# A change to a kernel

A Trainium2 kernel in Tile. Each change is traced through the code before it is run; then its result is given, and at the end why.

## The inputs

From the reference program:

~~~python
D_MODEL = 4096
BATCH = 1
SEQ = 256
DEPTH = 1
D_MIX = D_MODEL
D_GLA = D_MIX // 2
D_S5 = D_MIX - D_GLA
GLA_HEADS = 4
GLA_DK_TOTAL = D_GLA // 2
GLA_DK = GLA_DK_TOTAL // GLA_HEADS
GLA_DV = D_GLA // GLA_HEADS
GLA_GATE_RANK = 16
GLA_GATE_TAU = 16.0
GLA_CHUNK = 64
S5_GROUP = 16
S5_GROUPS = D_S5 // S5_GROUP
S5_STATE = 64
S5_DT_MIN = 1e-3
S5_DT_MAX = 1e-1
DEEPNORM_ALPHA = (2.0 * DEPTH) ** 0.25
DEEPNORM_BETA = (8.0 * DEPTH) ** -0.25
NORM_EPS = 1e-5
SPLIT_IDX = (
    GLA_DK_TOTAL,
    2 * GLA_DK_TOTAL,
    2 * GLA_DK_TOTAL + D_GLA,
    2 * GLA_DK_TOTAL + D_GLA + GLA_GATE_RANK,
    2 * GLA_DK_TOTAL + 2 * D_GLA + GLA_GATE_RANK,
    2 * GLA_DK_TOTAL + 2 * D_GLA + GLA_GATE_RANK + D_S5,
)
D_IN = 2 * GLA_DK_TOTAL + 2 * D_GLA + GLA_GATE_RANK + 2 * D_S5
kernel_name = 'hymba_gla_s5_deepnorm_adaln'
_first_inputs = setup_inputs
_narrow_inputs = setup_inputs
~~~

The reference program's inputs, by name, type and shape:

~~~text
x: float32 [1, 256, 4096]
c: float32 [1, 4096]
w_ada: float32 [1, 4096, 12288]
b_ada: float32 [1, 12288]
w_in: float32 [1, 4096, 10256]
w_gla_gate: float32 [1, 16, 1024]
b_gla_gate: float32 [1, 1024]
gla_norm_g: float32 [1, 512]
s5_lambda_re: float32 [1, 128, 64]
s5_lambda_im: float32 [1, 128, 64]
s5_log_dt: float32 [1, 128]
s5_b_re: float32 [1, 128, 64, 16]
s5_b_im: float32 [1, 128, 64, 16]
s5_c_re: float32 [1, 128, 16, 64]
s5_c_im: float32 [1, 128, 16, 64]
s5_d: float32 [1, 2048]
w_glu: float32 [1, 2048, 2048]
b_glu: float32 [1, 2048]
w_out: float32 [1, 4096, 4096]
ln_g: float32 [1, 4096]
ln_b: float32 [1, 4096]
~~~

## The kernel

This version passes the check below.

~~~python
import math
from contextlib import ExitStack, contextmanager
import numpy as np
import concourse.bass as bass
import concourse.tile as tile
from concourse import mybir
from concourse._compat import with_exitstack
F32 = mybir.dt.float32
F32R = mybir.dt.float32r
I32 = mybir.dt.int32
U32 = mybir.dt.uint32
AF = mybir.ActivationFunctionType
ALU = mybir.AluOpType
PSUM = bass.MemoryType.PSUM
P = 128
D = 4096
SEQ = 256
NH = 4
CH = 64
NCH = SEQ // CH
TAU = 16.0
DK_SCALE = 256 ** -0.5
DV = 512
EPS = 1e-5
ALPHA = 2.0 ** 0.25
NPAIR = 64
NB = 4
SPS, RAWS, HIS, LOS, T0 = 20, 6, 3, 3, 5
LATE, BG_LATE = 60, 100
ADA_LEAD = 1
RATES = (1.3, 0.85)
GATE_RATES = (1.2, 0.2, 0.7, 0.6, 0.6)
PAIRED = (6, 7, 7, 7, 7, 8, 7)
KINDS = (
    [("zs", i) for i in range(4)]
    + [("u", i) for i in range(4)]
    + [("qk", 0), ("va", 0), ("vb", 0), ("zg", 0)]
    + [c for h in range(1, 4) for c in (("qk", h), ("v", h), ("zg", h))]
)
WIDTHS = {"va": 256, "vb": 272}
FIRST_V = KINDS.index(("vb", 0))
S5_AT = KINDS.index(("qk", 0))
TAGS = {"rows": ("gr", 1), "x": ("s2", 4), "ta": ("s2", 4), "w1": ("s2", 4), "lam": ("s2", 4), "bc": ("s1", 2), "sc1": ("s0", 2), "sc2": ("s0", 2)}
COL0 = {"v": 2048, "zg": 4112, "u": 6160, "zs": 8208}
class Emit:
    def __init__(self, tc, ctx, io):
        self.tc, self.nc, self.io = tc, tc.nc, io
        pool = lambda name, bufs, **k: ctx.enter_context(tc.tile_pool(name=name, bufs=bufs, **k))
        self.cp = pool("cp", 1)
        self.sp = pool("sp", SPS)
        self.bp = pool("bp", 1)
        self.rp = pool("rp", RAWS)
        self.wp = pool("wp", HIS)
        self.tp = pool("tp", 1)
        self.dp = pool("dp", 1, space=bass.MemoryType.DRAM)
        self.mm = pool("mm", 2, space=PSUM)
        self.px = pool("px", 2, space=PSUM)
        self.pz = pool("pz", 2, space=PSUM)
        self.n = 0
    def nm(self, s):
        self.n += 1
        return f"{s}_{self.n}"
    def slot(self, shape, dt=F32, name="s"):
        return self.sp.tile(shape, dt, tag="s4", name=self.nm(name))
    def raw(self, shape, src):
        t = self.rp.tile(shape, F32, tag="raw", name=self.nm("raw"))
        self.nc.sync.dma_start(out=t, in_=src)
        return t
    def banks(self):
        return self.mm.tile([P, 2, 512], F32, tag="mm", name=self.nm("mm"))
    def xbank(self, shape=(P, 512)):
        return self.px.tile(list(shape), F32, tag="px", name=self.nm("px"))
    def zbank(self, shape=(P, 512)):
        return self.pz.tile(list(shape), F32, tag="pz", name=self.nm("pz"))
    def tmp(self, shape, tag):
        n = int(np.prod(shape[1:]))
        slot, bufs = TAGS.get(tag) or (("g2", 4) if n > 64 else ("t0", T0))
        return self.tp.tile(list(shape), F32, tag=slot, name=self.nm(tag), bufs=bufs)
    @contextmanager
    def later(self, n):
        self.tc.cur_priority = self.tc.cur_priority + n
        yield
        self.tc.cur_priority = self.tc.cur_priority - n
    def split(self, src):
        nc = self.nc
        hi = self.wp.tile(list(src.shape), F32R, tag="hi", name=self.nm("hi"))
        lo = self.wp.tile(list(src.shape), F32R, tag="lo", name=self.nm("lo"), bufs=LOS)
        nc.scalar.copy(out=hi, in_=src)
        nc.vector.tensor_tensor(out=lo, in0=src, in1=hi.bitcast(F32), op=ALU.subtract)
        return hi, lo
    def consts(self):
        nc, cp, io = self.nc, self.cp, self.io
        def load(name, shape, src):
            t = cp.tile(shape, F32, name=name)
            nc.sync.dma_start(out=t, in_=src)
            return t
        self.ct = load("ct", [P, 32], io["c_col"])
        self.silu_c = cp.tile([P, 32], F32, name="silu_c")
        nc.scalar.activation(out=self.silu_c, in_=self.ct, func=AF.Silu)
        self.ones = cp.tile([P, 1], F32, name="ones")
        nc.vector.memset(self.ones, 1.0)
        self.bada = load("bada", [P, 2, 32], io["b_ada_ss"])
        self.bglu = load("bglu", [P, 16], io["b_glu"])
        self.bgate = load("bgate", [P, 8], io["b_gla_gate"])
        self.ident = load("ident", [P, P], io["ident"])
        self.eye4 = load("eye4", [P, 32], io["eye4"])
        self.causal = load("causal", [P, P], io["causal"])
        self.smask = load("smask", [P, SEQ], io["smask"])
        self.dcol = load("dcol", [32, 64], io["s5_d"])
        self.gg = load("gg", [P, DV // P], io["gla_norm_g"])
    def ada_sums(self, piece):
        nc = self.nc
        self.rows = rows = self.tmp([P, 1024], "rows")
        for kt in range(32):
            t = self.raw([P, 1024], self.io["ada"][piece, kt])
            c = self.silu_c[:, kt : kt + 1]
            if kt == 0:
                nc.vector.tensor_scalar(out=rows, in0=t, scalar1=c, scalar2=None, op0=ALU.mult)
            else:
                nc.vector.scalar_tensor_tensor(out=rows, in0=t, scalar=c, in1=rows, op0=ALU.mult, op1=ALU.add)
            yield
    def ada_steps(self, unit):
        nc, io = self.nc, self.io
        xs = [self.tmp([P, 2, SEQ], "x") for _ in range(2)]
        for i in range(2):
            nc.gpsimd.dma_start(out=xs[i], in_=io["xT"][:, unit * 4 + 2 * i : unit * 4 + 2 * i + 2, :])
        yield from self.ada_sums(unit)
        ps = self.xbank([P, 2, 4, 64])[:, :, :, 0]
        for s in range(2):
            for kt in range(4):
                nc.tensor.matmul(ps[:, s, kt : kt + 1], lhsT=self.rows[:, 512 * s + kt * P : 512 * s + kt * P + P],
                                 rhs=self.ones[:, 0:1], start=True, stop=True)
        m1 = self.tmp([P, 2, 4], "m1")
        nc.vector.tensor_tensor(out=m1, in0=ps, in1=self.bada[:, :, unit * 4 : unit * 4 + 4], op=ALU.add)
        nc.vector.tensor_scalar(out=m1[:, 1], in0=m1[:, 1], scalar1=1.0, scalar2=None, op0=ALU.add)
        hi = self.slot([P, 4, SEQ], F32R, "hhi")
        lo = self.slot([P, 4, SEQ], F32R, "hlo")
        for kt in range(4):
            x = xs[kt // 2][:, kt % 2]
            nc.scalar.activation(out=x, in_=x, func=AF.Identity, scale=m1[:, 1, kt : kt + 1], bias=m1[:, 0, kt : kt + 1])
            nc.scalar.copy(out=hi[:, kt], in_=x)
            nc.vector.tensor_tensor(out=lo[:, kt], in0=x, in1=hi[:, kt].bitcast(F32), op=ALU.subtract)
        self.h[unit] = (hi, lo)
        yield
    def alloc_acc(self):
        acc = lambda name, n: [self.slot([P, 2, 512], name=name) for _ in range(n)]
        zsu = self.bp.tile([P, 8, 2, 512], F32, tag="b32", name="zsu")
        self.acc = {"qk": acc("qk", NH), "v": acc("v", NH), "zg": acc("zg", NH),
                    "zs": [zsu[:, i] for i in range(4)], "u": [zsu[:, 4 + i] for i in range(4)]}
        self.glr = self.cp.tile([P, 2, 16], F32, name="glr")
        self.glrt = self.cp.tile([16, SEQ], F32, name="glrt")
        self.zsd = self.dp.tile([P, 16, SEQ], F32, tag="zsd", name="zsd")
    def win_chunk(self, idx, units, first, last):
        nc, io = self.nc, self.io
        kind, i = KINDS[idx]
        w = WIDTHS.get(kind, 512)
        ps = self.banks()
        for n, unit in enumerate(units):
            hhi, hlo = self.h[unit]
            for half in range(2):
                src = io[f"w_{kind}"][2 * unit + half] if kind in WIDTHS else io["w_in"][idx - 2 * (idx > FIRST_V), 2 * unit + half]
                whi, wlo = self.split(self.raw([P, 2, w], src))
                todo = [(m, kt, t, r) for ts in (((hhi, whi), (hlo, whi)), ((hhi, wlo),)) for m in range(2) for kt in range(2) for t, r in ts]
                begun, left = set(), [t[0] for t in todo]
                for m, kt, t, r in todo:
                    left.remove(m)
                    st = n + half == 0 and m not in begun
                    en = n == len(units) - 1 and half == 1 and m not in left
                    begun.add(m)
                    nc.tensor.matmul(ps[:, m, 0:w], lhsT=t[:, 2 * half + kt, m * P : m * P + P], rhs=r[:, kt], start=st, stop=en)
        if kind == "va":
            parts = [(self.acc["v"][0][:, :, 0:256], ps[:, :, 0:256])]
        elif kind == "vb":
            parts = [(self.acc["v"][0][:, :, 256:512], ps[:, :, 0:256]), (self.glr, ps[:, :, 256:272])]
        else:
            parts = [(self.acc[kind][i], ps)]
        for d, p in parts:
            if first:
                nc.scalar.copy(out=d, in_=p)
            else:
                nc.vector.tensor_tensor(out=d, in0=p, in1=d, op=ALU.add)
        if not last:
            return
        dst = parts[0][0]
        if kind == "zg":
            nc.scalar.activation(out=dst, in_=dst, func=AF.Silu)
        if kind == "zs":
            for half in range(2):
                st = self.tmp([P, 2, SEQ], "zst")
                nc.scalar.activation(out=st, in_=self.turned(dst, 2 * half), func=AF.Silu)
                nc.gpsimd.dma_start(out=self.zsd[:, 4 * i + 2 * half : 4 * i + 2 * half + 2], in_=st)
        if kind == "u":
            self.s5_u4(i)
        if kind == "vb":
            tp = self.xbank()[0:16, 0:SEQ]
            for m in range(2):
                nc.tensor.transpose(out=tp[:, m * P : m * P + P], in_=self.glr[:, m], identity=self.ident)
            nc.scalar.copy(out=self.glrt, in_=tp)
    def turned(self, src, t0):
        tp = self.xbank([P, 2, SEQ])
        for t in range(2):
            for m in range(2):
                self.nc.tensor.transpose(out=tp[:, t, m * P : m * P + P], in_=src[:, m, (t0 + t) * P : (t0 + t + 1) * P], identity=self.ident)
        return tp
    def exp_exact(self, out, x, t):
        v = self.nc.vector
        C = 12582912.0
        xc, n, r, p, b = t
        v.tensor_scalar(out=xc, in0=x, scalar1=-170.0, scalar2=170.0, op0=ALU.max, op1=ALU.min)
        v.tensor_scalar(out=n, in0=xc, scalar1=math.log2(math.e), scalar2=C, op0=ALU.mult, op1=ALU.add)
        v.tensor_scalar(out=n, in0=n, scalar1=-C, scalar2=None, op0=ALU.add)
        v.scalar_tensor_tensor(out=r, in0=n, scalar=-0.693359375, in1=xc, op0=ALU.mult, op1=ALU.add)
        v.scalar_tensor_tensor(out=r, in0=n, scalar=2.12194440e-4, in1=r, op0=ALU.mult, op1=ALU.add)
        v.tensor_scalar(out=p, in0=r, scalar1=1.0 / 5040, scalar2=None, op0=ALU.mult)
        for k in (720, 120, 24, 6, 2, 1):
            v.scalar_tensor_tensor(out=p, in0=p, scalar=1.0 / k, in1=r, op0=ALU.add, op1=ALU.mult)
        v.tensor_scalar(out=p, in0=p, scalar1=1.0, scalar2=None, op0=ALU.add)
        for _ in range(2):
            v.tensor_scalar(out=xc, in0=n, scalar1=-126.0, scalar2=127.0, op0=ALU.max, op1=ALU.min)
            v.tensor_tensor(out=n, in0=n, in1=xc, op=ALU.subtract)
            v.tensor_scalar(out=xc, in0=xc, scalar1=127.0, scalar2=8388608.0, op0=ALU.add, op1=ALU.mult)
            v.tensor_copy(out=b, in_=xc)
            v.tensor_tensor(out=p, in0=p, in1=b.bitcast(F32), op=ALU.mult)
        v.tensor_copy(out=out, in_=p)
    def sincos(self, sin, cos, z, t):
        v = self.nc.vector
        C = 12582912.0
        k, r, r2, s, c, m, a, b = t
        v.tensor_scalar(out=k, in0=z, scalar1=2.0 / math.pi, scalar2=C, op0=ALU.mult, op1=ALU.add)
        v.tensor_scalar(out=k, in0=k, scalar1=-C, scalar2=None, op0=ALU.add)
        v.scalar_tensor_tensor(out=r, in0=k, scalar=-1.5703125, in1=z, op0=ALU.mult, op1=ALU.add)
        v.scalar_tensor_tensor(out=r, in0=k, scalar=-4.837512969970703125e-4, in1=r, op0=ALU.mult, op1=ALU.add)
        v.scalar_tensor_tensor(out=r, in0=k, scalar=-7.54978995489188216e-8, in1=r, op0=ALU.mult, op1=ALU.add)
        v.tensor_tensor(out=r2, in0=r, in1=r, op=ALU.mult)
        v.tensor_scalar(out=s, in0=r2, scalar1=-1.9515295891e-4, scalar2=8.3321608736e-3, op0=ALU.mult, op1=ALU.add)
        v.tensor_tensor(out=s, in0=s, in1=r2, op=ALU.mult)
        v.scalar_tensor_tensor(out=s, in0=s, scalar=-1.6666654611e-1, in1=r2, op0=ALU.add, op1=ALU.mult)
        v.tensor_tensor(out=s, in0=s, in1=r, op=ALU.mult)
        v.tensor_tensor(out=s, in0=s, in1=r, op=ALU.add)
        v.tensor_scalar(out=c, in0=r2, scalar1=2.443315711809948e-5, scalar2=-1.388731625493765e-3, op0=ALU.mult, op1=ALU.add)
        v.tensor_tensor(out=c, in0=c, in1=r2, op=ALU.mult)
        v.scalar_tensor_tensor(out=c, in0=c, scalar=4.166664568298827e-2, in1=r2, op0=ALU.add, op1=ALU.mult)
        v.scalar_tensor_tensor(out=c, in0=c, scalar=-0.5, in1=r2, op0=ALU.add, op1=ALU.mult)
        v.tensor_scalar(out=c, in0=c, scalar1=1.0, scalar2=None, op0=ALU.add)
        v.tensor_scalar(out=m, in0=k, scalar1=0.25, scalar2=C, op0=ALU.mult, op1=ALU.add)
        v.tensor_scalar(out=m, in0=m, scalar1=-C, scalar2=None, op0=ALU.add)
        v.scalar_tensor_tensor(out=m, in0=m, scalar=-4.0, in1=k, op0=ALU.mult, op1=ALU.add)
        v.tensor_tensor(out=a, in0=m, in1=m, op=ALU.mult)
        v.tensor_scalar(out=a, in0=a, scalar1=1.0, scalar2=None, op0=ALU.is_equal)
        v.tensor_scalar(out=b, in0=a, scalar1=-1.0, scalar2=1.0, op0=ALU.mult, op1=ALU.add)
        v.tensor_tensor(out=r, in0=a, in1=c, op=ALU.mult)
        v.tensor_tensor(out=r2, in0=b, in1=s, op=ALU.mult)
        v.tensor_tensor(out=r, in0=r, in1=r2, op=ALU.add)
        v.tensor_scalar(out=k, in0=m, scalar1=-0.5, scalar2=None, op0=ALU.is_lt)
        v.scalar_tensor_tensor(out=k, in0=m, scalar=1.5, in1=k, op0=ALU.is_gt, op1=ALU.add)
        v.tensor_scalar(out=k, in0=k, scalar1=-2.0, scalar2=1.0, op0=ALU.mult, op1=ALU.add)
        v.tensor_tensor(out=sin, in0=r, in1=k, op=ALU.mult)
        v.tensor_tensor(out=r, in0=a, in1=s, op=ALU.mult)
        v.tensor_tensor(out=r2, in0=b, in1=c, op=ALU.mult)
        v.tensor_tensor(out=r, in0=r, in1=r2, op=ALU.add)
        v.tensor_scalar(out=k, in0=m, scalar1=0.5, scalar2=None, op0=ALU.is_gt)
        v.scalar_tensor_tensor(out=k, in0=m, scalar=-1.5, in1=k, op0=ALU.is_lt, op1=ALU.add)
        v.tensor_scalar(out=k, in0=k, scalar1=-2.0, scalar2=1.0, op0=ALU.mult, op1=ALU.add)
        v.tensor_tensor(out=cos, in0=r, in1=k, op=ALU.mult)
    def cmul(self, out, a, b, t):
        v = self.nc.vector
        v.tensor_tensor(out=t, in0=a[:, 0:1].broadcast_to([P, 2, 64]), in1=b, op=ALU.mult)
        v.tensor_tensor(out=out, in0=a[:, 1:2].broadcast_to([P, 2, 64]), in1=b[:, ::-1], op=ALU.mult)
        v.tensor_tensor(out=out[:, 0], in0=t[:, 0], in1=out[:, 0], op=ALU.subtract)
        v.tensor_tensor(out=out[:, 1], in0=t[:, 1], in1=out[:, 1], op=ALU.add)
    def s5_params(self):
        nc, cp = self.nc, self.cp
        v = nc.vector
        lam = self.tmp([P, 3, 64], "lam")
        nc.gpsimd.dma_start(out=lam, in_=self.io["s5_lam"])
        sc = self.slot([P, 13, 64], name="s5scratch")
        ib = sc[:, 12].bitcast(I32)
        lr, li, ld = lam[:, 0], lam[:, 1], lam[:, 2]
        s = [sc[:, i] for i in range(12)]
        dt, zr, zi, mag = s[0], s[1], s[2], s[3]
        self.exp_exact(dt, ld, (s[4], s[5], s[6], s[7], ib))
        v.tensor_tensor(out=zr, in0=lr, in1=dt, op=ALU.mult)
        v.tensor_tensor(out=zi, in0=li, in1=dt, op=ALU.mult)
        self.exp_exact(mag, zr, (s[4], s[5], s[6], s[7], ib))
        self.pw = cp.tile([P, 3, 4, 64], F32, name="pw")
        self.af = cp.tile([P, 3, 4, 64], F32, name="af")
        self.a4 = cp.tile([P, 2, 2, 64], F32, name="a4")
        pw, af, a4 = self.pw, self.af, self.a4
        sn, cs = s[0], s[1]
        self.sincos(sn, cs, zi, s[4:12])
        a = sc[:, 10:12]
        v.tensor_tensor(out=a[:, 0], in0=mag, in1=cs, op=ALU.mult)
        v.tensor_tensor(out=a[:, 1], in0=mag, in1=sn, op=ALU.mult)
        den, nr, t, w = s[2], s[3], s[4], s[5]
        ni = a[:, 1]
        v.tensor_tensor(out=den, in0=lr, in1=lr, op=ALU.mult)
        v.tensor_tensor(out=t, in0=li, in1=li, op=ALU.mult)
        v.tensor_tensor(out=den, in0=den, in1=t, op=ALU.add)
        v.reciprocal(out=den, in_=den)
        v.tensor_scalar(out=nr, in0=a[:, 0], scalar1=-1.0, scalar2=None, op0=ALU.add)
        f = af[:, 0:2, 0]
        v.tensor_tensor(out=t, in0=nr, in1=lr, op=ALU.mult)
        v.tensor_tensor(out=w, in0=ni, in1=li, op=ALU.mult)
        v.tensor_tensor(out=t, in0=t, in1=w, op=ALU.add)
        v.tensor_tensor(out=f[:, 0], in0=t, in1=den, op=ALU.mult)
        v.tensor_tensor(out=t, in0=ni, in1=lr, op=ALU.mult)
        v.tensor_tensor(out=w, in0=nr, in1=li, op=ALU.mult)
        v.tensor_tensor(out=t, in0=t, in1=w, op=ALU.subtract)
        v.tensor_tensor(out=f[:, 1], in0=t, in1=den, op=ALU.mult)
        t2 = sc[:, 6:8]
        for k in range(1, 4):
            self.cmul(af[:, 0:2, k], a, af[:, 0:2, k - 1], t2)
        v.tensor_copy(out=pw[:, 1:3, 3], in_=a)
        for k in range(2, -1, -1):
            self.cmul(pw[:, 1:3, k], a, pw[:, 1:3, k + 1], t2)
        for o, i in ((pw[:, 0], pw[:, 2]), (af[:, 1], af[:, 1]), (af[:, 2], af[:, 0])):
            v.tensor_scalar(out=o, in0=i, scalar1=-1.0, scalar2=None, op0=ALU.mult)
        p4 = pw[:, 1:3, 0]
        for i in range(2):
            v.tensor_copy(out=a4[:, 0, i], in_=p4[:, 0])
        v.tensor_scalar(out=a4[:, 1, 0], in0=p4[:, 1], scalar1=-1.0, scalar2=None, op0=ALU.mult)
        v.tensor_copy(out=a4[:, 1, 1], in_=p4[:, 1])
        self.pad = [cp.tile([P, NB, 2, 4, 2, 16], F32, name=f"pad{i}") for i in range(2)]
        self.w0 = [cp.tile([P, NB, P], F32, name=f"w0_{i}") for i in range(2)]
        for t in self.pad + self.w0:
            nc.gpsimd.memset(t, 0.0)
    def pad_products(self, pad, src, co, m, on_act=False):
        nc = self.nc
        sh = [P, NB, 8, 16]
        ts = []
        for part, m in enumerate((m, 1 - m)):
            t = self.tmp(sh, "ta")
            c = co[:, m : m + 2].rearrange("p r k n -> p n (r k)").unsqueeze(3).broadcast_to(sh)
            nc.vector.tensor_tensor(out=t, in0=src[:, :, part, :].unsqueeze(2).broadcast_to(sh), in1=c, op=ALU.mult)
            ts.append(t.rearrange("p n r h -> p (n r) h"))
        if on_act:
            nc.vector.tensor_tensor(out=ts[0], in0=ts[0], in1=ts[1], op=ALU.add)
        for g in range(2):
            sl = slice(64 * g, 64 * g + 64)
            o = pad[sl, :, :, :, g, :].rearrange("p n r k h -> p (n r k) h")
            if on_act:
                nc.scalar.copy(out=o, in_=ts[0][sl])
            else:
                nc.vector.tensor_tensor(out=o, in0=ts[0][sl], in1=ts[1][sl], op=ALU.add)
    def s5_u4(self, i):
        nc = self.nc
        self.u4.append(self.slot([P, 16, 64], name="u4"))
        for half in range(2):
            uv = self.turned(self.acc["u"][i], 2 * half).rearrange("p t (c j) -> p t j c", j=4)
            for a in range(4):
                for j in range(4):
                    nc.scalar.copy(out=self.u4[i][32 * j : 32 * j + 32, 8 * half + a : 8 * half + 8 : 4, :], in_=uv[32 * a : 32 * a + 32, :, j, :])
    def s5_load(self, src):
        t = self.tmp([P, NB, src.shape[2], 16], "bc")
        self.nc.gpsimd.dma_start(out=t, in_=src)
        return t
    def s5_inputs(self):
        nc = self.nc
        flat = "p k g h -> p (k g h)"
        e = self.bp.tile([P, 162, 2, 32], F32, tag="b32", name="e")
        self.e, self.bcols = [e[:, 1:65], e[:, 98:162]], e[:, 65:97]
        nc.gpsimd.memset(e[:, 0:98:97], 0.0)
        self.moved = [e[:, 0:97], e[:, 65:161]]
        scans = [self.s5_scan(0), self.s5_scan(1)]
        self.scans = scans
        nb = NPAIR // NB
        scan = lambda b, n: drive(scans[0], n) if b >= 8 else None
        loads = {b: self.s5_load(self.io["s5_b"][b]) for b in range(2)}
        prep = lambda b: self.pad_products(self.pad[b % 2], loads.pop(b), self.pw[:, :, :, b * NB : (b + 1) * NB], 1, True)
        prep(0)
        for b in range(nb):
            pad, w1s = self.pad[b % 2], []
            for n2 in range(NB // 2):
                tps = self.zbank([P, 2, 2, P])
                for m in range(2):
                    for ri in range(2):
                        nc.tensor.transpose(out=tps[:, m, ri], in_=pad[:, 2 * n2 + m, ri].rearrange(flat), identity=self.ident)
                w1s.append(self.tmp([P, 2, 2, P], "w1"))
                nc.scalar.copy(out=w1s[-1], in_=tps)
                if n2 == 0 and b + 1 < nb:
                    prep(b + 1)
                    if b + 2 < nb:
                        loads[b + 2] = self.s5_load(self.io["s5_b"][b + 2])
                scan(b, 3)
                yield
            eps = self.zbank([P, 2, 64, NB])
            for n in range(NB):
                pr = b * NB + n
                for ri in range(2):
                    nc.tensor.matmul(eps[:, ri, :, n], lhsT=w1s[n // 2][:, n % 2, ri], rhs=self.u4[pr // 16][:, pr % 16, :],
                                     start=True, stop=True)
            n0 = b * NB % 32
            nc.scalar.copy(out=self.e[b // 8][:, :, :, n0 : n0 + NB].rearrange("p c r n -> p r c n"), in_=eps)
            scan(b, 2)
            yield
    def s5_scan(self, h):
        v, e = self.nc.vector, self.e[h]
        a = self.a4[:, :, :, 32 * h : 32 * h + 32]
        for c in range(1, 64):
            t1 = self.tmp([P, 2, 32], "sc1")
            t2 = self.tmp([P, 2, 32], "sc2")
            v.tensor_tensor(out=t1, in0=a[:, 0], in1=e[:, c - 1], op=ALU.mult)
            v.tensor_tensor(out=t2, in0=a[:, 1], in1=e[:, c - 1, ::-1], op=ALU.mult)
            v.tensor_tensor(out=t1, in0=t1, in1=e[:, c], op=ALU.add)
            v.tensor_tensor(out=e[:, c], in0=t1, in1=t2, op=ALU.add)
            yield
    def s5_prep(self, b):
        if b % 8 == 0:
            self.nc.gpsimd.dma_start(out=self.bcols, in_=self.io["s5_bd"][b // 8])
        ct = self.s5_load(self.io["s5_c"][b]) if self.ct_next is None else self.ct_next
        self.ct_next = self.s5_load(self.io["s5_c"][b + 1]) if b + 1 < NPAIR // NB else None
        self.pad_products(self.pad[b % 2], ct, self.af[:, :, :, b * NB : (b + 1) * NB], 0)
        sh = [32, NB, 32]
        self.nc.vector.tensor_tensor(out=self.dd[b % 2][0:32], in0=self.eye4[0:32].unsqueeze(1).broadcast_to(sh),
                                     in1=self.dcol[:, b * NB : (b + 1) * NB].unsqueeze(2).broadcast_to(sh), op=ALU.mult)
    def s5_states(self, b):
        nc = self.nc
        pad = self.pad[b % 2]
        moved = self.moved[b // 8]
        y0, l0 = ((0, 65), (32, 0))[b // 8]
        yps = self.zbank([P, NB, P])
        for n in range(NB):
            for ri in range(2):
                nc.tensor.matmul(yps[:, n, 0 : moved.shape[1]], lhsT=pad[:, n, ri].rearrange("p k g h -> p (k g h)"),
                                 rhs=moved[:, :, ri, (b * NB + n) % 32], start=ri == 0, stop=ri == 1)
        kt = self.tmp([P, NB, 32], "kt")
        nc.vector.tensor_tensor(out=kt, in0=yps[:, :, l0 : l0 + 32], in1=self.dd[b % 2], op=ALU.add)
        ys = self.tmp([P, NB, 64], "ys")
        nc.scalar.copy(out=ys, in_=yps[:, :, y0 : y0 + 64])
        return kt, ys
    def s5_lags(self, b, kt):
        nc = self.nc
        w0 = self.w0[b % 2]
        kps = self.xbank()[:, 0:P]
        nc.tensor.transpose(out=kps, in_=kt.rearrange("p n h -> p (n h)"), identity=self.ident)
        for n in range(NB):
            for j in range(4):
                nc.scalar.copy(out=w0[32 * j : 32 * j + 32, n, 32 * j : P], in_=kps[32 * n : 32 * n + 32, 0 : P - 32 * j])
    def s5_outputs(self):
        nc = self.nc
        nb = NPAIR // NB
        self.y = []
        self.ct_next = None
        self.dd = [self.cp.tile([P, NB, 32], F32, name=f"dd{i}") for i in range(2)]
        for t in self.dd:
            nc.gpsimd.memset(t, 0.0)
        self.s5_prep(0)
        yield
        nxt = None
        for b in range(-1, nb):
            ys = nxt
            if b < 7:
                drive(self.scans[1], 4)
            if b + 1 < nb:
                kt, nxt = self.s5_states(b + 1)
            if b + 2 < nb:
                self.s5_prep(b + 2)
            yield
            if b < 7:
                drive(self.scans[1], 4)
            if b >= 0:
                o = self.zbank([P, NB, 64])
                for n in range(NB):
                    pr = b * NB + n
                    nc.tensor.matmul(o[:, n], lhsT=self.w0[b % 2][:, n], rhs=self.u4[pr // 16][:, pr % 16, :], start=True, stop=True)
                nc.vector.tensor_tensor(out=o, in0=o, in1=ys, op=ALU.add)
                if b % 4 == 0:
                    self.y.append(self.slot([P, 4, SEQ], name="y"))
                yv = self.y[-1][:, b % 4].rearrange("p (j c) -> p j c", j=4)
                for a in range(NB):
                    for j in range(4):
                        nc.scalar.activation(out=yv[32 * a : 32 * a + 32, j], in_=o[32 * j : 32 * j + 32, a], func=AF.Gelu_apprx_tanh)
                yield
            if b + 1 < nb:
                self.s5_lags(b + 1, kt)
                yield
    def glu_prepare(self):
        nc = self.nc
        yhl = self.bp.tile([P, 4, 2, 4, SEQ], F32R, tag="b32", name="yhl")
        self.yh = [yhl[:, q, 0] for q in range(4)]
        self.yl = [yhl[:, q, 1] for q in range(4)]
        for q in range(4):
            nc.scalar.copy(out=self.yh[q], in_=self.y[q])
            nc.vector.tensor_tensor(out=self.yl[q], in0=self.y[q], in1=self.yh[q].bitcast(F32), op=ALU.subtract)
    def glu_chunk(self, cc):
        nc, io = self.nc, self.io
        q, t0 = cc // 2, 2 * (cc % 2)
        ps = self.banks()[:, 0].rearrange("p (m t) -> p m t", m=2)
        if cc % 2 == 0:
            zs = self.slot([P, 4, SEQ], name="zsq")
            nc.gpsimd.dma_start(out=zs, in_=self.zsd[:, 4 * q : 4 * q + 4])
            yq = self.y[q].rearrange("p t (j c) -> p t j c", j=4)
            nc.vector.tensor_tensor(out=yq, in0=yq, in1=zs.rearrange("p t (c j) -> p t j c", j=4), op=ALU.mult)
        for u in range(4):
            raw = self.raw([P, 4, 256], io["w_glu"][cc, u])
            whi, wlo = self.split(raw)
            todo = [(m, kt, w, t) for ts in (((whi, self.yh[u]), (whi, self.yl[u])), ((wlo, self.yh[u]),))
                    for m in range(2) for kt in range(4) for w, t in ts]
            for j, (m, kt, w, t) in enumerate(todo):
                nc.tensor.matmul(ps[:, m], lhsT=w[:, kt, m * P : m * P + P], rhs=t[:, kt, :],
                                 start=u == 0 and j == 0, stop=u == 3 and j == len(todo) - 1)
            yield
        sg = self.tmp([P, 2, SEQ], "sg")
        for m in range(2):
            nc.scalar.activation(out=sg[:, m], in_=ps[:, m], func=AF.Sigmoid, bias=self.bglu[:, 2 * cc + m : 2 * cc + m + 1])
        nc.vector.tensor_tensor(out=sg, in0=self.y[q][:, t0 : t0 + 2], in1=sg, op=ALU.mult)
        if cc % 2 == 0:
            self.oh[4 + q] = self.slot([P, 4, SEQ], F32R, "ohi")
            self.ol[4 + q] = self.slot([P, 4, SEQ], F32R, "olo")
        hi, lo = (t[4 + q][:, t0 : t0 + 2].rearrange("p t (c j) -> p t j c", j=4) for t in (self.oh, self.ol))
        sg = sg.rearrange("p t (j c) -> p t j c", j=4)
        nc.scalar.copy(out=hi, in_=sg)
        nc.vector.tensor_tensor(out=lo, in0=sg, in1=hi.bitcast(F32), op=ALU.subtract)
    def gla_head(self, h):
        nc = self.nc
        v = nc.vector
        qk = self.slot([P, 2, 2, SEQ], name="qkt")
        q, k = qk[:, 0], qk[:, 1]
        ps = self.xbank([P, 2, SEQ])
        wg = self.tmp([16, 2, P], "wg")
        nc.gpsimd.dma_start(out=wg, in_=self.io["w_gla_gate"][:, h])
        for t in range(2):
            nc.tensor.matmul(ps[:, t], lhsT=wg[:, t], rhs=self.glrt, start=True, stop=True)
        x = self.tmp([P, 2, SEQ], "gx")
        for t in range(2):
            nc.scalar.activation(out=x[:, t], in_=ps[:, t], func=AF.Identity, bias=self.bgate[:, 2 * h + t : 2 * h + t + 1])
        l = self.tmp([P, 2, SEQ], "gl")
        nc.scalar.activation(out=l, in_=x, func=AF.Abs)
        nc.scalar.activation(out=l, in_=l, func=AF.Exp, scale=-1.0)
        nc.scalar.activation(out=l, in_=l, func=AF.Ln, bias=self.ones[:, 0:1])
        v.scalar_tensor_tensor(out=x, in0=x, scalar=0.0, in1=l, op0=ALU.min, op1=ALU.subtract)
        for t in range(2):
            v.tensor_tensor_scan(out=l[:, t], data0=self.smask, data1=x[:, t], initial=0.0, op0=ALU.mult, op1=ALU.add)
        ds_ = self.tmp([P, 2, NCH, NCH], "ds")
        nc.gpsimd.memset(ds_, 0.0)
        lv = l.rearrange("p t (c n) -> p t c n", n=CH)
        for c in range(1, NCH):
            v.tensor_tensor(out=ds_[:, :, c, 0:c], in0=ds_[:, :, c - 1, 0:c],
                            in1=lv[:, :, c - 1, CH - 1 : CH].broadcast_to([P, 2, c]), op=ALU.add)
        nc.scalar.activation(out=ds_, in_=ds_, func=AF.Exp, scale=1.0 / TAU)
        nc.scalar.activation(out=x, in_=l, func=AF.Exp, scale=1.0 / TAU)
        v.scalar_tensor_tensor(out=q, in0=self.turned(self.acc["qk"][h], 0), scalar=DK_SCALE, in1=x, op0=ALU.mult, op1=ALU.mult)
        nc.scalar.activation(out=x, in_=l, func=AF.Exp, scale=-1.0 / TAU)
        v.tensor_tensor(out=k, in0=self.turned(self.acc["qk"][h], 2), in1=x, op=ALU.mult)
        ap = self.xbank([P, 3, P])
        kv = k.rearrange("p t (c n) -> p t c n", n=CH)
        for c in range(NCH):
            njt = 1 if c < 2 else 2
            if c == 0:
                kd = k
            else:
                kd = self.tmp([P, 2, 2 * njt, CH], f"kd{njt}")
                v.tensor_tensor(out=kd, in0=kv[:, :, 0 : 2 * njt],
                                in1=ds_[:, :, c, 0 : 2 * njt].unsqueeze(3).broadcast_to([P, 2, 2 * njt, CH]), op=ALU.mult)
                kd = kd.rearrange("p t c n -> p t (c n)")
            for jt in range(njt):
                o = ap[:, jt + c // 2, CH * (c % 2) : CH * (c % 2) + CH]
                for t in range(2):
                    nc.tensor.matmul(o, lhsT=kd[:, t, jt * P : jt * P + P], rhs=q[:, t, c * CH : c * CH + CH],
                                     start=t == 0, stop=t == 1)
        att = self.tmp([P, 3, P], "att")
        nc.gpsimd.memset(att, 0.0)
        v.tensor_copy(out=att[:, 1], in_=ap[:, 1])
        for i in (0, 2):
            v.copy_predicated(att[:, i], self.causal.bitcast(U32), ap[:, i])
        zg = self.acc["zg"][h]
        ss = self.tmp([P, 2], "ss")
        ops = []
        for it in range(2):
            ps = self.xbank()
            for jt in range(it + 1):
                nc.tensor.matmul(ps, lhsT=att[:, jt + it], rhs=self.acc["v"][h][:, jt], start=jt == 0, stop=jt == it)
            sq = self.tmp([P, DV], "sq")
            nc.scalar.activation(out=sq, in_=ps, func=AF.Square, accum_out=ss[:, it : it + 1])
            ops.append(ps)
        rs = self.rsqrt(ss, 1.0 / DV, 2)
        for it in range(2):
            v.scalar_tensor_tensor(out=zg[:, it], in0=ops[it], scalar=rs[:, it : it + 1], in1=zg[:, it],
                                   op0=ALU.mult, op1=ALU.mult)
        o = zg
        hi = self.slot([P, 4, SEQ], F32R, "ohi")
        lo = self.slot([P, 4, SEQ], F32R, "olo")
        for it in range(2):
            tp = self.xbank([P, 4, P])
            for t in range(4):
                nc.tensor.transpose(out=tp[:, t], in_=o[:, it, t * P : t * P + P], identity=self.ident)
            for t in range(4):
                ht, g = hi[:, t, it * P : it * P + P], self.gg[:, t : t + 1]
                nc.scalar.activation(out=ht, in_=tp[:, t], func=AF.Copy, scale=g)
                v.scalar_tensor_tensor(out=lo[:, t, it * P : it * P + P], in0=tp[:, t], scalar=g, in1=ht.bitcast(F32),
                                       op0=ALU.mult, op1=ALU.subtract)
        self.oh[h], self.ol[h] = hi, lo
    def rsqrt(self, x, scale, n):
        v = self.nc.vector
        a = self.tmp([P, n], "rsa")
        y = self.tmp([P, n], "rsy")
        t = self.tmp([P, n], "rst")
        v.tensor_scalar(out=a, in0=x, scalar1=scale, scalar2=EPS, op0=ALU.mult, op1=ALU.add)
        v.tensor_copy(out=t, in_=a.bitcast(I32))
        v.tensor_scalar(out=t, in0=t, scalar1=-0.5, scalar2=1597463007.0, op0=ALU.mult, op1=ALU.add)
        v.tensor_copy(out=y.bitcast(I32), in_=t)
        for _ in range(3):
            v.scalar_tensor_tensor(out=t, in0=y, scalar=-0.5, in1=y, op0=ALU.mult, op1=ALU.mult)
            v.tensor_tensor(out=t, in0=t, in1=a, op=ALU.mult)
            v.scalar_tensor_tensor(out=y, in0=t, scalar=1.5, in1=y, op0=ALU.add, op1=ALU.mult)
        return y
    def gate_steps(self):
        nc, io = self.nc, self.io
        self.gates = []
        for qd in range(4):
            yield from self.ada_sums(8 + qd)
            gate = self.dp.tile([1, 1024], F32, tag=f"gate{qd}", name=f"gate{qd}")
            for j in range(2):
                b = self.tmp([1, 512], "gb")
                nc.gpsimd.dma_start(out=b, in_=io["b_ada_g"][:, qd * 1024 + j * 512 : qd * 1024 + j * 512 + 512])
                ps = self.xbank()
                nc.tensor.matmul(ps[0:1], lhsT=self.ones[:, 0:1], rhs=self.rows[:, 512 * j : 512 * j + 512], start=True, stop=True)
                nc.vector.tensor_tensor(out=b, in0=ps[0:1], in1=b, op=ALU.add)
                nc.gpsimd.dma_start(out=gate[:, 512 * j : 512 * j + 512], in_=b)
            self.gates.append(gate)
    def wout(self, cc, half):
        nc, io = self.nc, self.io
        ps = self.banks()
        for n4 in range(4):
            hi, lo = self.oh[4 * half + n4], self.ol[4 * half + n4]
            for n2 in range(2):
                raw = self.raw([P, 2, 512], io["w_out"][cc, half * 8 + n4 * 2 + n2])
                whi, wlo = self.split(raw)
                todo = [(m, it, t, w) for ts in (((hi, whi), (lo, whi)), ((hi, wlo),)) for m in range(2) for it in range(2) for t, w in ts]
                first, last = n4 + n2 == 0, n4 + n2 == 4
                for j, (m, it, t, w) in enumerate(todo):
                    nc.tensor.matmul(ps[:, it], lhsT=t[:, 2 * n2 + m, it * P : it * P + P], rhs=w[:, m],
                                     start=first and j in (0, 2), stop=last and j >= len(todo) - 2)
                yield
        if half == 0:
            self.part[cc] = self.slot([P, 2, 512], name="part")
            nc.scalar.copy(out=self.part[cc], in_=ps)
        else:
            nc.vector.tensor_tensor(out=self.part[cc], in0=ps, in1=self.part[cc], op=ALU.add)
        yield
    def residual(self, cc):
        nc, io = self.nc, self.io
        v = nc.vector
        r = self.part[cc]
        x = self.slot([P, 2, 512], name="xo")
        nc.gpsimd.dma_start(out=x, in_=io["x_tok"][cc])
        g = self.tmp([P, 1, 512], "lng")
        nc.gpsimd.dma_start(out=g[:, 0], in_=io["ln_g"][cc * 512 : cc * 512 + 512].partition_broadcast(P))
        gate = self.tmp([P, 1, 512], "gate")
        nc.gpsimd.dma_start(out=gate[:, 0], in_=self.gates[cc // 2][0, 512 * (cc % 2) : 512 * (cc % 2) + 512].partition_broadcast(P))
        v.tensor_tensor(out=r, in0=r, in1=gate.broadcast_to([P, 2, 512]), op=ALU.mult)
        v.scalar_tensor_tensor(out=r, in0=x, scalar=ALPHA, in1=r, op0=ALU.mult, op1=ALU.add)
        for it in range(2):
            v.bn_stats(out=self.stats[:, it, cc], in_=r[:, it])
        return lambda: v.tensor_tensor(out=r, in0=r, in1=g.broadcast_to([P, 2, 512]), op=ALU.mult)
    def ln_rows(self):
        nc = self.nc
        x = self.tmp([P, 2, 32], "lnx")
        nc.gpsimd.dma_start(out=x, in_=self.io["ln_gb"])
        hi, lo = (self.wp.tile([P, 2, 32], F32R, tag=t, name=f"ln{t}", bufs=None if t == "hi" else LOS) for t in ("hi", "lo"))
        nc.scalar.copy(out=hi, in_=x)
        nc.vector.tensor_tensor(out=lo, in0=x, in1=hi.bitcast(F32), op=ALU.subtract)
        self.lnd = self.dp.tile([5, D], F32R, tag="lnd", name="lnd")
        for i, (t, j) in enumerate(((hi, 0), (hi, 0), (lo, 0), (hi, 1), (lo, 1))):
            nc.gpsimd.dma_start(out=self.lnd[i].rearrange("(p n) -> p n", p=P), in_=t[:, j])
    def layer_norm(self, rest):
        nc, io = self.nc, self.io
        v = nc.vector
        gb = self.bp.tile([5, 8, 512], F32R, tag="b32", name="gbr")
        nc.gpsimd.dma_start(out=gb, in_=self.lnd.rearrange("r (c n) -> r c n", n=512))
        cols = self.tmp([P, 2, 5], "ncols")
        nc.gpsimd.memset(cols, 1.0)
        mv = self.tmp([P, 2, 2], "mv")
        for it in range(2):
            v.bn_aggr(out=mv[:, it], in_=self.stats[:, it].rearrange("p c s -> p (c s)"))
        rs = self.rsqrt(mv[:, :, 1], 1.0, 2)
        nm = self.tmp([P, 2], "nm")
        v.scalar_tensor_tensor(out=nm, in0=mv[:, :, 0], scalar=-1.0, in1=rs, op0=ALU.mult, op1=ALU.mult)
        nh = self.tmp([P, 2], "nh")
        v.tensor_copy(out=nh.bitcast(F32R), in_=nm)
        for j in (0, 2):
            v.tensor_copy(out=cols[:, :, j], in_=nh)
        v.tensor_tensor(out=cols[:, :, 1], in0=nm, in1=nh, op=ALU.subtract)
        tp = self.xbank()[0:5, 0 : 2 * P].rearrange("r (i p) -> r i p", i=2)
        for it in range(2):
            nc.tensor.transpose(out=tp[:, it], in_=cols[:, it], identity=self.ident)
        nt = self.wp.tile([5, 2, P], F32R, tag="hi", name="nt")
        nc.scalar.copy(out=nt, in_=tp)
        rest()
        for cc in range(8):
            r = self.part[cc]
            ps = self.banks()
            for it in range(2):
                nc.tensor.matmul(ps[:, it], lhsT=nt[:, it], rhs=gb[:, cc], start=True, stop=True)
                v.scalar_tensor_tensor(out=r[:, it], in0=r[:, it], scalar=rs[:, it : it + 1], in1=ps[:, it], op0=ALU.mult, op1=ALU.add)
            nc.sync.dma_start(out=io["out"][:, cc * 512 : cc * 512 + 512].rearrange("(i p) n -> p i n", p=P), in_=r)
def drive(g, n=1):
    for _ in range(n):
        if next(g, "end") == "end":
            return False
    return True
class Stages:
    def __init__(self, *stages):
        self.stages, self.due = list(stages), 0.0
    def step(self, rate=None):
        if self.stages:
            g, r = self.stages[0]
            self.due += r if rate is None else rate
            n = int(self.due)
            self.due -= n
            if not drive(g, n):
                self.stages.pop(0)
                self.due = 0.0
    def finish(self):
        for g, _ in self.stages:
            drive(g, 999)
        self.stages = []
def chain(*gs):
    for g in gs:
        yield from g
def win_plan():
    nch = len(KINDS)
    paired = [[]]
    for b in range(1, 8):
        n = PAIRED[b - 1]
        paired.append(list(range(nch - n, nch) if b % 2 == 1 else range(n)))
    paired.append([])
    plan = []
    for b in range(8):
        pairs = [(n, [b - 1, b]) for n in paired[b]]
        alone = [(n, [b]) for n in range(nch) if n not in paired[b] + paired[b + 1]]
        plan.append(alone + pairs if b == 7 else pairs + alone)
    return plan
@with_exitstack
def hymba_layer(ctx: ExitStack, tc: tile.TileContext, io):
    em = Emit(tc, ctx, io)
    em.h = {}
    em.part = {}
    em.consts()
    em.alloc_acc()
    em.stats = em.cp.tile([P, 2, 8, 6], F32, name="stats")
    em.oh, em.ol = [None] * 8, [None] * 8
    drive(em.ada_steps(0), 99)
    with em.later(LATE):
        em.s5_params()
        em.ln_rows()
    em.u4 = []
    s5 = Stages((em.s5_inputs(), RATES[0]), (em.s5_outputs(), RATES[1]))
    nch = len(KINDS)
    ada = chain(*[em.ada_steps(u) for u in range(1, 8)])
    plan = win_plan()
    marks, at = [], 0
    for b, visits in enumerate(plan):
        marks.append(at)
        at += sum(len(us) for _, us in visits)
    marks[0], pos, done = 0, 0, 0
    gt = Stages((em.gate_steps(), 1))
    for b, visits in enumerate(plan):
        for n, us in visits:
            last = us[-1] == 7
            em.win_chunk(n, us, us[0] == 0, last)
            pos += len(us)
            want = round(33 * np.interp(pos + ADA_LEAD, marks, range(8)))
            drive(ada, want - done)
            done = max(done, want)
            kind, i = KINDS[n]
            steps = range(len(us) if kind in WIDTHS else 2 * len(us))
            if b == 7:
                for _ in steps:
                    gt.step(GATE_RATES[0] if n < S5_AT else GATE_RATES[1])
            if last and n >= S5_AT:
                with em.later(LATE):
                    for _ in steps:
                        s5.step()
                if kind == "zg":
                    em.gla_head(i)
    for cc in range(8):
        for i, _ in enumerate(em.wout(cc, 0)):
            if i < 8:
                with em.later(BG_LATE):
                    s5.step()
                gt.step(GATE_RATES[2])
    s5.finish()
    em.glu_prepare()
    for cc in range(8):
        for _ in em.glu_chunk(cc):
            gt.step(GATE_RATES[3])
    left = []
    for cc in range(8):
        for i, _ in enumerate(em.wout(cc, 1)):
            gt.step(GATE_RATES[4])
            if i == 4 and left and len(em.gates) > left[0] // 2:
                em.residual(left.pop(0))()
        left.append(cc)
    gt.finish()
    for cc in left[:-1]:
        em.residual(cc)()
    em.layer_norm(em.residual(left[-1]))
def _layout(inputs):
    a = {k: np.asarray(v) for k, v in inputs.items()}
    f = np.ascontiguousarray
    d = {}
    x = a["x"][0]
    d["xT"] = f(x.T.reshape(32, P, SEQ).transpose(1, 0, 2))
    d["x_tok"] = f(x.reshape(2, P, 8, 512).transpose(2, 1, 0, 3))
    d["c_col"] = f(a["c"].reshape(32, P).T)
    w = a["w_ada"][0]
    ss = w[:, : 2 * D].reshape(32, P, 2, 8, 512).transpose(3, 0, 1, 2, 4).reshape(8, 32, P, 1024)
    gate = w[:, 2 * D :].reshape(32, P, 4, 1024).transpose(2, 0, 1, 3)
    d["ada"] = np.concatenate([ss, gate])
    d["b_ada_ss"] = f(a["b_ada"][0, : 2 * D].reshape(2, 32, P).transpose(2, 0, 1))
    d["b_ada_g"] = f(a["b_ada"][:, 2 * D :])
    w = a["w_in"][0]
    pieces = lambda c0, n: w[:, c0 : c0 + n].reshape(16, 2, P, n).transpose(0, 2, 1, 3)
    chunk = lambda kind, i: (np.concatenate([pieces(256 * i, 256), pieces(1024 + 256 * i, 256)], 3) if kind == "qk"
                             else pieces(COL0[kind] + 512 * i, 512))
    d["w_in"] = f(np.stack([chunk(kind, i) for kind, i in KINDS if kind not in WIDTHS]))
    d["w_va"], d["w_vb"] = f(pieces(2048, 256)), np.concatenate([pieces(2304, 256), pieces(4096, 16)], 3)
    d["w_gla_gate"] = f(a["w_gla_gate"][0].reshape(16, NH, 2, P))
    d["b_gla_gate"] = f(a["b_gla_gate"][0].reshape(8, P).T)
    d["gla_norm_g"] = f(a["gla_norm_g"][0].reshape(DV // P, P).T)
    pairs = lambda t: t.reshape(NPAIR, 2, 64).transpose(1, 2, 0).reshape(P, NPAIR)
    ldt = np.broadcast_to(a["s5_log_dt"][0][:, None], (128, 64))
    d["s5_lam"] = f(np.stack([pairs(a["s5_lambda_re"][0]), pairs(a["s5_lambda_im"][0]), pairs(ldt)], 1))
    bl = lambda t: t.reshape(NPAIR, 2, 64, 16).transpose(1, 2, 0, 3).reshape(P, NPAIR, 16)
    cl = lambda t: t.reshape(NPAIR, 2, 16, 64).transpose(1, 3, 0, 2).reshape(P, NPAIR, 16)
    cut = lambda re, im: np.stack([re, im], 2).reshape(P, NPAIR // NB, NB, 2, 16).transpose(1, 0, 2, 3, 4)
    b, c = cut(bl(a["s5_b_re"][0]), bl(a["s5_b_im"][0])), cut(cl(a["s5_c_re"][0]), cl(a["s5_c_im"][0]))
    bd = np.zeros((2, P, 2, 16, 2, 32), np.float32)
    flat = np.stack([bl(a["s5_b_re"][0]), bl(a["s5_b_im"][0])], 3).reshape(P, 2, 32, 16, 2).transpose(1, 0, 3, 4, 2)
    for g in range(2):
        bd[:, 64 * g : 64 * g + 64, g] = flat[:, 64 * g : 64 * g + 64]
    d["s5_b"], d["s5_c"], d["s5_bd"] = f(b), f(c), bd.reshape(2, P, 32, 2, 32)
    d["s5_d"] = f(a["s5_d"][0].reshape(64, 32).T)
    d["w_glu"] = f(a["w_glu"][0].reshape(4, 4, P, 8, 256).transpose(3, 0, 2, 1, 4))
    d["b_glu"] = f(a["b_glu"][0].reshape(16, P).T)
    d["w_out"] = f(a["w_out"][0].reshape(16, 2, P, 8, 512).transpose(3, 0, 2, 1, 4))
    d["ln_g"] = f(a["ln_g"][0])
    d["ln_gb"] = f(np.stack([a["ln_g"].reshape(P, 32), a["ln_b"].reshape(P, 32)], 1))
    d["ident"] = np.eye(P, dtype=np.float32)
    d["eye4"] = np.tile(np.eye(32, dtype=np.float32), (4, 1))
    d["causal"] = np.triu(np.ones((P, P), np.float32))
    sm = np.ones((P, SEQ), np.float32)
    sm[:, ::CH] = 0.0
    d["smask"] = sm
    return d
def kernel(**inputs):
    import concourse.bacc as _bacc
    from concourse.bass_utils import run_bass_kernel_spmd as _run
    d = _layout(inputs)
    nc = _bacc.Bacc("TRN2", target_bir_lowering=False, num_devices=1, dynamic_dma_scratch_size=8192)
    io = {}
    for name, t in d.items():
        io[name] = nc.dram_tensor(f"in_{name}", t.shape, mybir.dt.from_np(t.dtype), kind="ExternalInput").ap()
    io["out"] = nc.dram_tensor("out_0", (SEQ, D), F32, kind="ExternalOutput").ap()
    with tile.TileContext(nc, schedule_with_timeline_sim=True) as tc:
        hymba_layer(tc, io)
    r = _run(nc, [{f"in_{k}": t for k, t in d.items()}], core_ids=[0])
    return r.results[0]["out_0"].reshape(1, SEQ, D)
~~~

## The check

Each version is built for the chip and then run in the instruction-level simulator with its race detector on. The run must end, and the outputs must be finite and agree with the reference within bounds. A version can fail by a data race, a semaphore race, a deadlock, NaN or inf, wrong values, a read of memory that it has not written, or a refusal by the build. The simulator fills memory that was never written with NaN and refuses most reads of bytes that still belong to an earlier tile. Tile gives a tile its slot at its first write; tiles of one tag take their slots in the order in which the code first writes them, while other ready work may be reordered; a deadlock over slots is found when the kernel is built.

## Change 1, to the kernel above

~~~diff
--- before.py
+++ after.py
@@ -29,13 +29,13 @@
 LATE, BG_LATE = 60, 100
 ADA_LEAD = 1
 RATES = (1.3, 0.85)
-GATE_RATES = (1.2, 0.2, 0.7, 0.6, 0.6)
+GATE_RATES = (0.85, 0.85, 0.85, 0.85, 0.85)
 PAIRED = (6, 7, 7, 7, 7, 8, 7)
 KINDS = (
-    [("zs", i) for i in range(4)]
-    + [("u", i) for i in range(4)]
+    [("u", i) for i in range(4)]
     + [("qk", 0), ("va", 0), ("vb", 0), ("zg", 0)]
     + [c for h in range(1, 4) for c in (("qk", h), ("v", h), ("zg", h))]
+    + [("zs", i) for i in range(4)]
 )
 WIDTHS = {"va": 256, "vb": 272}
 FIRST_V = KINDS.index(("vb", 0))
@@ -108,13 +108,18 @@
         self.smask = load("smask", [P, SEQ], io["smask"])
         self.dcol = load("dcol", [32, 64], io["s5_d"])
         self.gg = load("gg", [P, DV // P], io["gla_norm_g"])
-    def ada_sums(self, piece):
+    def ada_sums(self, piece, aside=False):
         nc = self.nc
         self.rows = rows = self.tmp([P, 1024], "rows")
         for kt in range(32):
             t = self.raw([P, 1024], self.io["ada"][piece, kt])
             c = self.silu_c[:, kt : kt + 1]
-            if kt == 0:
+            if aside:
+                o = t if kt else rows
+                nc.scalar.activation(out=o, in_=t, func=AF.Copy, scale=c)
+                if kt:
+                    nc.gpsimd.tensor_tensor(out=rows, in0=t, in1=rows, op=ALU.add)
+            elif kt == 0:
                 nc.vector.tensor_scalar(out=rows, in0=t, scalar1=c, scalar2=None, op0=ALU.mult)
             else:
                 nc.vector.scalar_tensor_tensor(out=rows, in0=t, scalar=c, in1=rows, op0=ALU.mult, op1=ALU.add)
@@ -364,7 +369,9 @@
         scans = [self.s5_scan(0), self.s5_scan(1)]
         self.scans = scans
         nb = NPAIR // NB
-        scan = lambda b, n: drive(scans[0], n) if b >= 8 else None
+        def scan(b, n):
+            with self.later(-LATE):
+                drive(scans[0], n if b >= 8 else 0)
         loads = {b: self.s5_load(self.io["s5_b"][b]) for b in range(2)}
         prep = lambda b: self.pad_products(self.pad[b % 2], loads.pop(b), self.pw[:, :, :, b * NB : (b + 1) * NB], 1, True)
         prep(0)
@@ -449,15 +456,15 @@
         nxt = None
         for b in range(-1, nb):
             ys = nxt
-            if b < 7:
-                drive(self.scans[1], 4)
+            with self.later(-BG_LATE):
+                drive(self.scans[1], 6)
             if b + 1 < nb:
                 kt, nxt = self.s5_states(b + 1)
             if b + 2 < nb:
                 self.s5_prep(b + 2)
             yield
-            if b < 7:
-                drive(self.scans[1], 4)
+            with self.later(-BG_LATE):
+                drive(self.scans[1], 6)
             if b >= 0:
                 o = self.zbank([P, NB, 64])
                 for n in range(NB):
@@ -514,8 +521,8 @@
     def gla_head(self, h):
         nc = self.nc
         v = nc.vector
-        qk = self.slot([P, 2, 2, SEQ], name="qkt")
-        q, k = qk[:, 0], qk[:, 1]
+        qk = self.acc["qk"][h]
+        q, k = (qk[:, t].rearrange("p (t n) -> p t n", t=2) for t in range(2))
         ps = self.xbank([P, 2, SEQ])
         wg = self.tmp([16, 2, P], "wg")
         nc.gpsimd.dma_start(out=wg, in_=self.io["w_gla_gate"][:, h])
@@ -539,9 +546,10 @@
                             in1=lv[:, :, c - 1, CH - 1 : CH].broadcast_to([P, 2, c]), op=ALU.add)
         nc.scalar.activation(out=ds_, in_=ds_, func=AF.Exp, scale=1.0 / TAU)
         nc.scalar.activation(out=x, in_=l, func=AF.Exp, scale=1.0 / TAU)
-        v.scalar_tensor_tensor(out=q, in0=self.turned(self.acc["qk"][h], 0), scalar=DK_SCALE, in1=x, op0=ALU.mult, op1=ALU.mult)
+        tq, tk = (self.turned(qk, t) for t in (0, 2))
+        v.scalar_tensor_tensor(out=q, in0=tq, scalar=DK_SCALE, in1=x, op0=ALU.mult, op1=ALU.mult)
         nc.scalar.activation(out=x, in_=l, func=AF.Exp, scale=-1.0 / TAU)
-        v.tensor_tensor(out=k, in0=self.turned(self.acc["qk"][h], 2), in1=x, op=ALU.mult)
+        v.tensor_tensor(out=k, in0=tk, in1=x, op=ALU.mult)
         ap = self.xbank([P, 3, P])
         kv = k.rearrange("p t (c n) -> p t c n", n=CH)
         for c in range(NCH):
@@ -608,7 +616,7 @@
         nc, io = self.nc, self.io
         self.gates = []
         for qd in range(4):
-            yield from self.ada_sums(8 + qd)
+            yield from self.ada_sums(8 + qd, True)
             gate = self.dp.tile([1, 1024], F32, tag=f"gate{qd}", name=f"gate{qd}")
             for j in range(2):
                 b = self.tmp([1, 512], "gb")
~~~

### Trace

1. Hunks, in order.
 - `GATE_RATES` becomes 0.85 throughout: pacing of `gate_steps`, with tags `gr`, `raw`, `g2`, `px`.
 - `KINDS`: the four `zs` chunks move from the front to the end; `FIRST_V` and `S5_AT` move with them.
 - `ada_sums(aside)`: scalar multiply in place in the raw tile, GPSIMD add into `rows`.
 - `scan` in `s5_inputs` and both drives in `s5_outputs`: priority offsets, and 6 scan steps instead of 4 with no `b < 7` guard.
 - `gla_head`: the `qkt` slot of tag `s4` goes; q and k overwrite `acc["qk"][h]`; both `turned` tiles (`px`) are made before the writes.
 - `gate_steps` passes `True`.

2. Weight indices after the reorder. The order is u 0-3, qk0 4, va 5, vb 6, zg0 7, heads 1-3 at 8-16, zs 17-20. `idx - 2 * (idx > FIRST_V)` with FIRST_V = 6 gives 0-4 for u0 to qk0, 5 for zg0, and 18 for zs3. `_layout` stacks the 19 chunks not in `WIDTHS` in the same order, so 0-18 match. This closes.

3. The gate path. `nc.scalar.activation(out=o, in_=t, func=AF.Copy, scale=c)` has a [P,1] scale, as `gla_head` uses with `AF.Copy`. `nc.gpsimd.tensor_tensor(out=rows, in0=t, in1=rows, op=ALU.add)` touches SBUF only, so the Trainium skill's rule that GPSIMD cannot reach PSUM is kept. At kt = 0 `o` is `rows`, so `rows` is written before it is read. The sum has the same 32 terms. Legal.

4. In-place q and k. `acc["qk"][h]` is [P,2,512]; each view `qk[:, t]` becomes [P,2,256], which is what the old q and k were. The line `tq, tk = (self.turned(qk, t) for t in (0, 2))` emits all transposes before either vector write, so Tile orders those reads ahead of the overwrite. Two `px` slots hold tq and tk; the gate `ps` tile before them is freed by the two `Identity` activations, and `ap` comes after tq's read. No cycle here.

5. Scan counts. `scans[0]` gets 3+3+2 = 8 per batch for b = 8..15, which is 64 against 63 yields, so it is finished before `s5_outputs`. `scans[1]` gets 12 per trip from b = -1: 60 after b = 3, and the first drive of b = 4 ends it. `s5_states(8)` is first emitted at b = 7, after that. `drive` on a finished generator only returns False. Neither `with self.later` holds a yield of the outer generator, so priorities are restored. This closes.

6. Slots of `s4`. Accumulators take 12, u4 takes 4, and h[6] and h[7] take 4: 20 of `SPS` = 20. Head h's `ohi` and `olo` come after the last uses of `acc["qk"][h]` and `acc["v"][h]`, which free two slots, and zg[h] frees a third later. The `qkt` demand is gone. This tag is no tighter than before.

7. The moved `zs` chunks and tag `b32`. `alloc_acc` makes one tile: `zsu = self.bp.tile([P, 8, 2, 512], F32, tag="b32", name="zsu")`, with `"zs"` at 0-3 and `"u"` at 4-7. The pool `bp` has bufs 1. `s5_inputs` makes `e = self.bp.tile([P, 162, 2, 32], F32, tag="b32", name="e")` and first writes it with `nc.gpsimd.memset(e[:, 0:98:97], 0.0)`. So e gets the only slot when every access to zsu has been made, those of zs3 among them.
 In the passing order zs and u both precede qk0, so zsu is dead at the first `s5.step()`. Now the first step comes after qk0 (idx 4), while zs is read at 17-20. Question: can the zs chunks proceed while e waits, given that later ready work may pass it?

8. What zs3 needs to release zsu: `mm`, `raw`, `hi`, `lo`, then `turned`, which writes a `px` tile for each half. The transposes read zsu. The `zst` tile (`g2`) is written only after the transposes, so a delayed `zst` alone would not hold zsu. During `s5_inputs`, S5 uses `pz`, `s2`, `s1`, `s0` and e, none of them in that list. So if S5 stayed within `s5_inputs` until zs3 is emitted, no cycle would follow. The question becomes how far S5 gets.

9. Counting S5 steps at b = 7. PAIRED[6] = 7 and b is odd, so `paired[7]` = 14..20, and the order is `alone + pairs`, that is 0..20. Steps: qk0 2, va 1, vb 1, zg0 2, idx 8-13 two each = 12; sum 18. Idx 14-20 have us = [6, 7], 4 each. After zs2 (idx 19) the sum is 18 + 24 = 42.
 `s5_inputs` yields 3 per batch, 48 in all. At rate 1.3, step 37 reaches 48.1, so 48 calls; step 38 makes the 49th, which ends the generator and pops the stage with due = 0. Step 39 at 0.85 makes 0 calls; step 40 (1.70) makes 1; step 41 (1.55) 1; step 42 (1.40) 1.
 Three calls into `s5_outputs` are thus emitted before zs3's `win_chunk`.

10. Those three calls. Call 1: the `dd` memsets and `s5_prep(0)`. Call 2: scan steps, `s5_states(0)` and `s5_prep(1)`. Call 3, still at b = -1: scan steps, then `self.s5_lags(b + 1, kt)`, that is `s5_lags(0, kt)`. It does `kps = self.xbank()[:, 0:P]` and `nc.tensor.transpose(out=kps, in_=kt...)`: a `px` tile whose first write reads `kt`. `kt` comes from `yps`, whose matmuls use `rhs=moved[...]`, a view of e.

11. The circle. zs3's two `turned` tiles are also tag `px`, and come after kps in the code. Tiles of one tag are first written in code order, so zs3's transposes wait for kps's first write. kps waits for kt, kt for yps, yps for e, e for the `b32` slot, the slot for zsu's release, and that release for zs3's transposes. Priorities and `later` cannot reorder first writes within a tag. A free second `px` slot does not help, because kps has not been first-written.

12. Could the count be off by a call? Float error in `due` cannot move 48.1 or 49.4 across an integer, nor 1.70, 1.55 and 1.40. Even one call fewer would leave kt and ys (`g2`) ahead of zs3's `zst`, but not block its transposes; the third call is what closes the circle, and it is made.

13. Weighing. Steps 2 to 6 give no fault. Step 11 depends on no timing: it is a cycle over the single `b32` slot and the order of `px`, found while the kernel is built, before any value is computed. The forecast is a deadlock.

Verdict before the run: it deadlocks (chance of passing: 4 in 100).

### Result

The version deadlocked.

~~~text
DeadlockException: Deadlock detected!
Tile e_6934 (needed by I-6935, InstMemset from kernel.py::367) is waiting for a slot of tag 'b32' of pool 'bp' (bufs=1); all of that tag's slots are held by zsu_108.
Tile bc_1412_7353 (needed by I-7354, InstDMACopy from kernel.py::360) is waiting for a slot of tag 's1' of pool 'tp' (bufs=2); all of that tag's slots are held by bc_1355_7083, bc_1371_7159.
Tile pz_1367_7145 (needed by I-7146, InstMatmult from kernel.py::384) is waiting for a slot of tag 'pz' of pool 'pz' (bufs=2); all of that tag's slots are held by pz_1341_7012, pz_1366_7135.
Tile mm_2137_10536 (needed by I-10543, InstMatmult from kernel.py::640) is waiting for a slot of tag 'mm' of pool 'mm' (bufs=2); all of that tag's slots are held by mm_1953_9659, mm_2068_10160.
Tile hi_2158_10646 (needed by I-10648, InstTensorCopy from kernel.py::88) is waiting for a slot of tag 'hi' of pool 'wp' (bufs=3); all of that tag's slots are held by hi_2139_10539, hi_2144_10579, hi_2154_10624.
Tile raw_2190_10861 (needed by I-10862, InstDMACopy from kernel.py::67) is waiting for a slot of tag 'raw' of pool 'rp' (bufs=6); all of that tag's slots are held by raw_2157_10644, raw_2161_10684, raw_2166_10724, raw_2176_10768, raw_2185_10822, raw_2186_10825.
Tile rows_2184_10821 (needed by I-10824, InstActivation from kernel.py::119) is waiting for a slot of tag 'gr' of pool 'tp' (bufs=1); all of that tag's slots are held by rows_1754_8848.
If the tiles on a line above must be live at the same time, raise bufs= for their tag or give some of them another tag.
  line 864, in kernel: with tile.TileContext(nc, schedule_with_timeline_sim=True) as tc:
~~~

## Trying a fix

Step 11 found it: `e_6934` waits for the one `b32` slot, held by `zsu_108`, whose last `zs` reads follow `kps` in `px`. A repair must end the `zs` reads before `e`; placing them after `u`, ahead of `qk` 0, needs no extra SBUF.

~~~diff
--- before.py
+++ after.py
@@ -34,7 +34,7 @@
 KINDS = (
     [("u", i) for i in range(4)]
+    + [("zs", i) for i in range(4)]
     + [("qk", 0), ("va", 0), ("vb", 0), ("zg", 0)]
     + [c for h in range(1, 4) for c in (("qk", h), ("v", h), ("zg", h))]
-    + [("zs", i) for i in range(4)]
 )
 WIDTHS = {"va": 256, "vb": 272}
~~~

`S5_AT` is 8 again, so every access to `zsu` is written before `e`. S5 gets 38 steps at b = 7, which end `s5_inputs` without a call into `s5_outputs`. Weight stacking follows `KINDS`, and no space is added. The risk left is a second fault in the in-place q and k, the GPSIMD sums or the new scan priorities; their slot counts (`s4` at 20, `g2` at 4) appear to hold. Chance of passing: 87 in 100.

The patched version passed the check.

The pass confirms that the cycle over `b32` is gone and that no second fault was hidden behind it; the version was not run on a chip. The patch cures the fault, since no access to `zsu` is emitted after `e`. It gives up the place of the `zs` chunks at the end, and with it the S5 steps that would precede them. The try's "must" is too strict: by step 8, `zs` reads written after `e` can still run while `e` waits, as long as S5 stays within `s5_inputs` until zs3 is emitted. Starting S5 after zs3, or holding it within `s5_inputs` until then, would also remove the circle; neither was run. No hunk was tested alone.

## Why change 1 failed

The case turns on a stated rule of the check: tiles of one tag are first written in the order in which the code writes them. With one slot in the tag, the later tile also waits for every access to the earlier one. Before the change `KINDS` put zs and u ahead of `("qk", 0)`, where `s5.step()` begins, so those accesses were all emitted before `e`.

On a chip. The build stops while the instructions are being ordered, so no program exists and nothing reaches a chip.

The trace in hindsight. The trace's forecast was right. Steps 9 to 11 decided it: the count of three calls into `s5_outputs` before zs3, then the circle through `b32` and `px`. Recounted: 18 + 24 = 42 steps, 3 × 16 = 48 yields, 49.4 at step 38, then 0, 1, 1, 1 calls; these agree.

The message confirms the `b32` edge in step 7. The `px` edge in step 11 is not printed there and stays a deduction from the code. The patched version keeps the gate, scan and in-place q and k edits, and its pass bears out steps 3 to 5 for those edits together in the simulator. Step 12's case of one call fewer was not run.

To carry over. When work is reordered around a tile whose slot a later tile must wait for, check that its last access is emitted before the later tile's dependents claim earlier places in any tag which that access needs. Count the generator calls to find which of them come first.
